# A change to a kernel

A Trainium2 kernel in raw Bass. Each change is traced through the code before it is run; then its result is given, and at the end why.

## The inputs

From the reference program:

~~~python
D_MODEL = 1024
BATCH = 1
SEQ = 256
DEPTH = 2
CHUNK = 128
N_SGU_GROUPS = 8
SGU_WIDTH = D_MODEL
SGU_GROUP = SGU_WIDTH // N_SGU_GROUPS
DIFF_HEAD_DIM = 64
N_DIFF_HEADS = D_MODEL // (2 * DIFF_HEAD_DIM)
DIFF_QK_WIDTH = N_DIFF_HEADS * 2 * DIFF_HEAD_DIM
DIFF_V_WIDTH = N_DIFF_HEADS * 2 * DIFF_HEAD_DIM
Q_BLOCK = 128
ROPE_THETA = 10000.0
N_BRANCH = 2
IN_WIDTH = 2 * SGU_WIDTH + 2 * DIFF_QK_WIDTH + DIFF_V_WIDTH + N_BRANCH * D_MODEL
SPLITS = [SGU_WIDTH, 2 * SGU_WIDTH, 2 * SGU_WIDTH + DIFF_QK_WIDTH,
          2 * SGU_WIDTH + 2 * DIFF_QK_WIDTH,
          2 * SGU_WIDTH + 2 * DIFF_QK_WIDTH + DIFF_V_WIDTH]
D_FF = 2816
ALPHA = (2.0 * DEPTH) ** 0.25
BETA = (8.0 * DEPTH) ** -0.25
LN_EPS = 1e-5
CHUNK_2 = 64
HEAD_DIM = 64
NORM_EPS = 1e-6
D_RWKV = D_MODEL // 2
N_RWKV_HEADS = D_RWKV // HEAD_DIM
D_CONV = D_MODEL // 2
CONV_WIDTH = 31
LORA_DECAY = 64
LORA_ICLR = 64
LORA_GATE = 128
GN_EPS = 1e-5 * HEAD_DIM
CONV_LN_EPS = 1e-5
N_C_LAYERS = DEPTH // 2
def setup_inputs(seed=0):
    out = dict(first_inputs(seed))
    for name, value in second_inputs(seed + 1).items():
        if name != "x":
            out[name + "_2"] = value
    return out
def setup_inputs(seed=0):
    import zlib
    import numpy as np
    out = dict(_drawn_inputs(seed))
    spreads = {}
    factors = {'gate_b': 8.0,
     'sgu_ln_g': 8.0,
     'sgu_ln_b': 8.0,
     'sgu_b': 8.0,
     'diff_ln_g': 8.0,
     'a_lnx_g_2': 4.812,
     'a_lnx_b_2': 3.525,
     'b_ln_g_2': 3.396,
     'b_ln_b_2': 3.613,
     'c_q_norm_g_2': 7.673,
     'c_k_norm_g_2': 8.0}
    for name, (base, spread) in spreads.items():
        noise = np.random.default_rng([zlib.crc32(name.encode()), seed]).standard_normal(out[name].shape)
        drawn = base * np.exp(spread * noise) if base else spread * noise
        out[name] = __import__('jax').numpy.asarray(drawn.astype(out[name].dtype))
    for name, factor in factors.items():
        out[name] = (out[name] * factor).astype(out[name].dtype)
    return out
~~~

## The kernel

This version passes the check below. Parts that the changes do not touch are left out, as marked.

~~~python
import math
from contextlib import ExitStack
import numpy as np
import concourse.bass as bass
import concourse.mybir as mybir
P = 128
T = 256
TB = T // P
D = 1024
KT = D // P
FF = 2816
STEP = 256
# ... lines 13 to 15 left out
HALF = 512
SLOTS = 6
UNIT = 2048
# ... lines 19 to 23 left out
HD = 64
# ... lines 25 to 31 left out
CONV = 31
# ... lines 33 to 39 left out
class Counts:
# ... lines 41 to 47 left out
    def next(self, name, k=1):
        self.count(name, k)
        return self.so_far(name)
    def hold(self):
        self.engine.sem_inc(self.held, 1)
# ... lines 53 to 58 left out
def program(nc, a, out):
# ... lines 60 to 69 left out
    arena = sb("arena", [P, 15360])
    assert nc.sbuf_base == arena_at + 4 * 15360
    wf = [sb(f"wf{s}", [P, UNIT])[:, :] for s in range(4)]
# ... lines 73 to 77 left out
    assert nc.sbuf_base == xT_at + 2 * 4 * KT * T
# ... lines 79 to 83 left out
    assert nc.sbuf_base == hT_at + 2 * 4 * 2 * T
# ... lines 85 to 89 left out
    scale = mhalf[:, P:P + 1]
# ... lines 91 to 95 left out
    bank = [ctx.enter_context(nc.psum_tensor(f"bank{i}", [P, HALF], f32)) for i in range(8)]
    def part(at, *shape):
        n = int(np.prod(shape))
        assert at + n <= 15360
        v = arena[:, at:at + n]
        if len(shape) == 2:
            return v.rearrange("p (a b) -> p a b", a=shape[0])
        if len(shape) == 3:
            return v.rearrange("p (a b c) -> p a b c", a=shape[0], b=shape[1])
        if len(shape) == 4:
            return v.rearrange("p (a b c d) -> p a b c d", a=shape[0], b=shape[1], c=shape[2])
        return v
    def over(name, at, *shape):
        return nc.alloc_sbuf_tensor_at(name, [P, *shape], f32r, offset=arena_at + 4 * at)
    for s, (f_at, h_at, l_at) in enumerate(((4096, 6144, 8192), (0, 10240, 12288)), 4):
        wf.append(part(f_at, UNIT))
# ... lines 112 to 142 left out
    dgain = part(14992, P)
    negm_f, identb_f = part(15120, P), part(15248, 64)
    negm_wide, identb = negm_f.bitcast(bf16), identb_f.bitcast(bf16)
    negm = negm_wide[:, P:T]
    yq = [y[:, i // 2, (i % 2) * HALF:(i % 2 + 1) * HALF] for i in range(4)]
    C11, C21, C12, C22 = yq
    part_v, part_1, part_5 = C21, C12, C22
    sumA = wf[5].rearrange("p (j k t) -> p j k t", j=4, k=4)
    sumA_h, sumA_l = (t[5].rearrange("p (j k t) -> p j k t", j=4, k=4) for t in (wh, wl))
    SUM1, SUM2, SUM3, SUM4 = range(4)
    bankX, bankY, bankZ = (bank[i][:, :] for i in (4, 5, 7))
    names = []
    def new(*ns):
        names.extend(ns)
    new("held", "start_ld", "const_ld", "x1_ld", "first_ld", "first_hi", "first_lo", "half", "pre_var", "pre_rstd")
    for s in range(SLOTS):
        new(f"ld{s}", f"hi{s}", f"lo{s}", f"used{s}")
    new("up", "pb", "h_silu", "h_ready", "ht_tr", "ht_hi", "ht_ready")
    new("tr", "xt_hi", "xt_ready", "x_ready", "gen0", "gen1")
    new("var", "rstd", "gains_ld", "dve", "act", "pool")
    new("sgu_ld", "v_ready", "sgw_tr", "sgw_ready", "sgu_mm", "ha_ready")
    new("rope", "rope_tr", "qk_ready")
    new("s_ready0", "s_ready1", "smax", "e_ready", "a_ready", "a_tr", "aT_ready", "o_ready", "o_out")
    new("o_sq", "hb_ready", "gate_on", "m_ready", "small_in", "small_out", "squared", "out_st")
    new("sq", "x_new", "done", "head_var", "head_rstd", "c_ld", "sel_ready", "cumT_ready", "eT1_tr", "eT1_ready")
# ... lines 168 to 174 stand in the diff
    SEM = {n: ctx.enter_context(nc.semaphore(n)) for n in names}
    block = ctx.enter_context(nc.Block())
    def bcast_row(ap, n):
        return bass.AP(tensor=ap.tensor, offset=ap.offset, ap=[[0, P], [1, n]])
    kq, kp = part(0, TB, RW), part(1024, TB, RW)
    k_new = part(2048, TB, RW)
    mu_lora, mu_k = part(3072, LORA), part(3328, RW)
    g_t = part(3072, TB, RW)
    kk = part(4096, TB, RW)
# ... lines 184 to 191 stand in the diff
    convw_rows = part(10240, RW)
    r_t = part(11264, TB, RW)
    glu = part(11264, TB, RW)
    rv_t = part(12288, TB, RW)
    cgate = part(12288, TB, RW)
    iclr_base, mu_r = part(13312, RW), part(13824, RW)
    decay_base = part(14336, RW)
    convw = part(14848, 4, 32)
    conv_b = part(14336, RW)
    k_grams = [part(at, 4, 2, P) for at in (0, 1024, 4096, 5120)]
    b_grams = [part(at, 4, P) for at in (10240, 10752, 8192, 8704)]
    w_s = part(13312, TB, RW)
    u_s = part(2048, TB, RW)
    y_rwkv = part(6144, TB, RW)
    y_conv = part(7168, TB, RW)
    y_sq = part(9216, TB, RW)
    yflat = y[:, :, :].rearrange("p b n -> p (b n)")
    def two(t):
        return t.rearrange("p (b n) -> p b n", b=TB)
    lora_q, lora_p, lora_m = (two(yflat[:, j * 512:(j + 1) * 512]) for j in range(3))
    loraT = yflat[:, 1536:2048].rearrange("p (w t) -> p w t", w=2)
    gluT = yflat[:, 0:4 * (CONV - 1 + T)].rearrange("p (c t) -> p c t", c=4)
    conv_g = yflat[:, 1152:1152 + RW]
    lora_up = hid[:, :, :].rearrange("p b n -> p (b n)")
    gate_up = sil[:, :, :].rearrange("p b n -> p (b n)")
    lnx_g, lnx_b = lora_up, gate_up
    k_k, k_a = (nc.alloc_sbuf_tensor_at(f"row{j}", [P, RW], f32, offset=hT_at + 4 * RW * j)[:, :] for j in range(2))
    mu_v, r_k = k_k, k_a
    gflat = gains[:, :, :].rearrange("p a n -> p (a n)")
    pair_t, pair_m = gflat[:, 0:P], gflat[:, P:2 * P]
    merge_m = [pair_m] + [gflat[:, (2 + m) * P:(2 + m) * P + HD] for m in range(5)]
    gram_m = gflat[:, 8 * P:10 * P].rearrange("p (w t) -> p w t", w=2)
    cum_in, cum_ex = gflat[:, 10 * P:11 * P], gflat[:, 11 * P:12 * P]
    tot_m = gflat[:, 12 * P:12 * P + 2]
    h_sum, h_rstd, bonus = (gflat[:, 1544 + 16 * j:1560 + 16 * j] for j in range(3))
    tot_s = gflat[:, 1592:1596]
    state = k_k.rearrange("p (q n) -> p q n", q=4)
    N_t, D_t, DT_t, Z_t = ([wf[s][:, g * HALF:(g + 1) * HALF].rearrange("p (a t) -> p a t", a=4) for g in range(4)]
                           for s in (0, 3, 2, 1))
    rows_T = [nc.alloc_sbuf_tensor_at(f"rows_T{b}", [P, 4, 4, P], f32, offset=xT_at + 4 * KT * T * b) for b in range(TB)]
# ... lines 232 to 238 stand in the diff
        return 2 * (i // 12) + i % 2
    def merge_level(i):
        return i % 12 // 2 + 1
    def blocks(b, w=0):
        return bank[b][:, 4 * HD * w:4 * HD * (w + 1)].rearrange("p (a t) -> p a t", a=4)
    def heads(t):
        return t.rearrange("p (h n) -> p h n", n=HD)
    def per_head(t):
        return t.rearrange("p (h a) -> p h a", a=1).broadcast_to([P, RH, HD])
    def both(t):
        return t.rearrange("p (a n) -> p a n", a=1).broadcast_to([P, TB, t.shape[1]])
    def four(t):
        return t.rearrange("p (a n) -> p a n", a=1).broadcast_to([P, 4, P])
    fqkT = part(0, 2, 8, T)
    fval = part(4096, TB, D)
    fgate = part(6144, TB, D)
    fsq_k = [fgate[:, b, HALF:D] for b in range(TB)]
    sel = part(12288, FOX, P)
    fe_t = part(12288, 2, 384)
    feT = part(13056, 2, 3, P)
    fatt = [part(13824 + 16 * q, 16) for q in range(2)]
    cum = hTh[0][0:SEL, 0, :]
    cumh, cuml = hTh[0][0:FOX, 0, :], hTh[0][32:32 + FOX, 0, :]
    fbias = part(14368, 1)[0:FOX, :]
    ones_c = part(14400, 1)[0:FOX, :]
# ... lines 264 to 271 left out
    def _(sp):
        c = Counts(sp, SEM["held"])
        def load(s, *pieces, to=None):
            sp.wait_ge(SEM[f"lo{s}"], c.so_far(f"lo{s}"))
            c.count(f"lo{s}")
            for dst, src in pieces:
                sp.dma_start(dst, src).then_inc(SEM[to or f"ld{s}"], 16)
        def rows(w):
            return w.rearrange("(k p) n -> p k n", p=P)
        def up_unit(w1, w3, j, s, h, to=None):
            dst = wf[s].rearrange("p (k n) -> p k n", k=4)
# ... lines 283 to 287 left out
        def down(w2, j, s=2):
            load(s, (wf[s].rearrange("p (k n) -> p k n", k=2), rows(w2[ds(j * STEP, STEP), :])))
        def half_panel(w, col, s, h):
            load(s, (wf[s].rearrange("p (k n) -> p k n", k=4), rows(w)[:, 4 * h:4 * h + 4, ds(col, HALF)]))
# ... lines 292 to 294 left out
        def ffn(w1, w3, w2, led=False, next_led=False, first=False):
            if first:
                sp.wait_ge(SEM["lo4"], c.so_far("lo4"))
                c.count("lo4")
                for w, m in ((w1, 0), (w3, 1)):
                    sp.dma_start(wf[4].rearrange("p (k n) -> p k n", k=4)[:, 2:4, m * STEP:(m + 1) * STEP],
                                 rows(w)[:, 2:4, 0:STEP]).then_inc(SEM["ld4"], 16)
                up_unit(w1, w3, 0, 5, 1)
            elif not led:
# ... lines 304 to 310 left out
            for i in range(BODIES):
# ... lines 312 to 330 left out
                sp.wait_ge(SEM["lo3"], c.so_far("lo3"))
# ... lines 332 to 336 left out
                sp.wait_ge(SEM["lo3"], c.so_far("lo3"))
                down(w2, jd, 2)
            down(w2, STEPS - 1, 3)
        def constants_in():
            for dst, src in ((mhalf[:, :], a["c_mhalf"]), (cs, a["c_rope"]), (tri, a["c_tri"]), (laminit, a["c_laminit"]),
                             (negm_f, a["c_negm"]), (identb_f, a["c_identb"])):
                sp.dma_start(dst, src).then_inc(SEM["const_ld"], 16)
        sp.dma_start(x[:, 0, :], a["x"][0, 0:P, :]).then_inc(SEM["start_ld"], 16)
        sp.dma_start(ident[:, :], a["c_ident"]).then_inc(SEM["start_ld"], 16)
        sp.dma_start(x[:, 1, :], a["x"][0, P:T, :]).then_inc(SEM["x1_ld"], 16)
        for n in STARTED:
            sp.sem_inc(SEM[n], 1)
        for l in range(DEPTH):
# ... lines 350 to 353 left out
                panel(w_in, n * HALF, pair)
            panel(w_br[0], 0, 0)
            panel(w_in, 13 * HALF, 1)
            panel(w_br[0], HALF, 1)
            for p in range(2):
                panel(w_br[1], p * HALF, p)
            sp.wait_ge(SEM["hb_ready"], c.next("hb_ready", TB))
            up_unit(w1[1], w3[1], 0, 4, 0)
            for p in range(2):
                panel(w_out, p * HALF, p)
            up_unit(w1[1], w3[1], 0, 5, 1)
            ffn(w1[1], w3[1], w2[1], True)
        w1, w3, w2 = a["ffn_w_gate_2"], a["ffn_w_up_2"], a["ffn_w_down_2"]
        ffn(w1[0, 0], w3[0, 0], w2[0, 0])
        wa = a["a_w_in_2"][0]
        panel(wa, 3 * HALF, 2)
        panel(wa, HALF, 0)
        panel(wa, 4 * HALF, 1)
        load(0, (wf[0].rearrange("p (k n) -> p k n", k=KT), rows(wa)[:, :, 2560:2816]))
        half_panel(wa, 0, 1, 0)
        half_panel(wa, 0, 2, 1)
        half_panel(wa, 2 * HALF, 3, 0)
        half_panel(wa, 2 * HALF, 1, 1)
        w_ab = a["ab_w_out_2"][0]
        half_panel(w_ab, 0, 0, 0)
        half_panel(w_ab, HALF, 2, 1)
        half_panel(w_ab, HALF, 3, 0)
        half_panel(w_ab, 0, 1, 1)
        sp.wait_ge(SEM["dt_mm"], c.next("dt_mm", 24))
        up(w1[0, 1], w3[0, 1], 1, 0)
        sp.wait_ge(SEM["y_mm"], c.next("y_mm", TB))
        up(w1[0, 1], w3[0, 1], 0, 4)
        ffn(w1[0, 1], w3[0, 1], w2[0, 1], led=True, next_led=True)
        ffn(w1[1, 0], w3[1, 0], w2[1, 0])
        wc = a["c_w_in_2"][0]
        panel(wc, 0, 2)
        panel(wc, D, 0)
        panel(wc, 2 * D, 1)
        load(4, (wf[4][:, 0:KT * FOX].rearrange("p (k n) -> p k n", k=KT), rows(wc)[:, :, 4 * D:4 * D + FOX]))
        for col, pair in ((HALF, 0), (D + HALF, 1), (2 * D + HALF, 0), (3 * D, 0), (3 * D + HALF, 1)):
            panel(wc, col, pair)
        for p in range(2):
            panel(a["c_w_out_2"][0], (1 - p) * HALF, p)
        sp.wait_ge(SEM["hb_ready"], c.next("hb_ready", 2 * TB))
        ffn(w1[1, 1], w3[1, 1], w2[1, 1])
        for b in range(TB):
            sp.wait_ge(SEM["done"], c.next("done"))
            sp.dma_start(out[0].rearrange("(b p) n -> p b n", p=P)[:, b, :], x[:, b, :]).then_inc(SEM["out_st"], 16)
        sp.wait_ge(SEM["out_st"], c.next("out_st", 16 * TB))
    @block.gpsimd
    def _(pool):
        c = Counts(pool, SEM["held"])
        def gains_load(*rows_):
            for i, r in enumerate(rows_):
                pool.dma_start(gains[:, i, :], bcast_row(r, D)).then_inc(SEM["gains_ld"], 16)
        def power(dst, src, n, got, to):
            pool.wait_ge(SEM[got], c.next(got))
# ... lines 411 to 486 left out
        shift(kp, kq, "prev1_ld")
        for dst, src in ((convw_rows[0:31, :], a["b_conv_w_2"][0]), (convw_rows[31:32, :], a["b_conv_b_2"]),
                         (mu_r, bcast_row(mu[0:1, 0:RW], RW))):
            pool.dma_start(dst, src).then_inc(SEM["ab_ld"], 16)
        pool.wait_ge(SEM["kk_ready"], c.next("kk_ready"))
        pool.dma_start(mu_v, bcast_row(mu[0:1, 2 * RW:3 * RW], RW)).then_inc(SEM["late_ld"], 16)
        power(h_rstd, h_sum, 16, "head_var", "head_rstd")
        pool.wait_ge(SEM["k_new"], c.next("k_new"))
        pool.wait_ge(SEM["g_ready"], c.next("g_ready", TB))
        for dst, src in ((r_k, bcast_row(a["a_r_k_2"].rearrange("o h n -> o (h n)"), RW)),
                         (conv_g, bcast_row(a["b_ln_g_2"], RW)), (conv_b, bcast_row(a["b_ln_b_2"], RW)),
                         (lnx_g, bcast_row(a["a_lnx_g_2"], RW)), (lnx_b, bcast_row(a["a_lnx_b_2"], RW))):
            pool.dma_start(dst, src).then_inc(SEM["late_ld"], 16)
        shift(kp, kq, "prev0_ld")
        def product(dst, s0, s1, op=ALU.mult):
            pool.tensor_tensor(dst, s0, s1, op).then_inc(SEM["made"], 1)
            pool.wait_ge(SEM["made"], c.next("made"))
        shift(kp, kq, "prev1_ld")
        pool.wait_ge(SEM["late_ld"], c.next("late_ld", 16 * 6))
        pool.wait_ge(SEM["rk_ready"], c.next("rk_ready"))
        product(r_t, r_t, k_new)
        pool.tensor_tensor(r_t, r_t, both(r_k), ALU.mult).then_inc(SEM["rk_made"], 1)
        def weight(j):
            return convw[:, 2:4, j:j + 1].broadcast_to([P, 2, T])
        pool.wait_ge(SEM["gluT_ready"], c.next("gluT_ready", TB))
        pool.wait_ge(SEM["cw_ready"], c.next("cw_ready"))
# ... lines 513 to 521 stand in the diff
            product(heads(r_t[:, b, :]), heads(rv_t[:, b, :]), per_head(bonus[:, 8 * b:8 * b + 8]))
        product(r_t, r_t, both(lnx_b), ALU.add)
        product(r_t, r_t, g_t)
        pool.tensor_tensor(g_t, g_t, both(lnx_g), ALU.mult).then_inc(SEM["post_made"], 1)
        power(h_rstd[:, 0:8], h_sum[:, 0:8], 8, "head_var", "head_rstd")
        for b in range(TB):
            norm(b)
        power(h_rstd[:, 8:16], h_sum[:, 8:16], 8, "head_var", "head_rstd")
        pool.wait_ge(SEM["ya_ready"], c.next("ya_ready", TB))
        two_norms(0, 3, 0, 4)
        two_norms(0, 5, 1, 0)
        loads = [(fbias, a["c_forget_bias_2"].rearrange("o d -> d o")), (ones_c, a["c_ones"][0:FOX, 0:1])]
        for w, n in enumerate(("c_q_norm_g_2", "c_k_norm_g_2")):
            for m in range(2):
                loads.append((qk_gain[m * HD:(m + 1) * HD, w:w + 1], a[n].rearrange("o d -> d o")))
        for dst, src in loads:
            pool.dma_start(dst, src).then_inc(SEM["c_ld"], 16)
        two_norms(1, 1, 1, 2)
        def head_norms():
            for b in range(TB):
                power(frs[:, b, :], fss[:, b, :], 8, "head_var", "head_rstd")
        pool.wait_ge(SEM["used5"], c.next("used5", 7))
        pool.dma_start(sel[0:SEL, :, :], a["c_sel"]).then_inc(SEM["c_ld"], 16)
        head_norms()
        head_norms()
        pool.wait_ge(SEM["c_ld"], c.next("c_ld", 16 * 7))
# ... lines 548 to 555 left out
    def _(act):
        c = Counts(act, SEM["held"])
        def prep(s, dmas=1):
# ... lines 559 to 561 left out
            act.activation(wh[s], wf[s], ACT.Copy).then_inc(SEM[f"hi{s}"], 1)
        def take_x(b, banks=(6, 7)):
            for r in range(2):
                act.wait_ge(SEM["tr"], c.next("tr"))
                act.activation(xTh[:, 4 * r:4 * r + 4, b * P:(b + 1) * P],
                               bank[banks[r]][:, :].rearrange("p (k t) -> p k t", k=4), ACT.Copy).then_inc(SEM["xt_hi"], 1)
        def cast(s, src):
            act.wait_ge(SEM[f"used{s}"], c.so_far(f"used{s}"))
            c.count(f"used{s}")
            act.activation(wh[s], src, ACT.Copy).then_inc(SEM[f"hi{s}"], 1)
        def snapshot(to, s):
            act.wait_ge(SEM[f"used{s}"], c.so_far(f"used{s}"))
            act.activation(to, bankX, ACT.Copy).then_inc(SEM["snap"], 1)
# ... lines 575 to 584 left out
        def take_hidden(b, i):
            act.wait_ge(SEM["ht_tr"], c.next("ht_tr"))
            act.activation(hTh[i][:, :, b * P:(b + 1) * P],
                           bank[6][:, :].rearrange("p (k t) -> p k t", k=2)[:, :, b * P:(b + 1) * P], ACT.Copy)\
# ... lines 589 to 622 left out
        def take_both(i, bk=6):
            act.wait_ge(SEM["ht_tr"], c.next("ht_tr"))
            act.activation(hTh[i][:, :, :], bank[bk][:, :].rearrange("p (k t) -> p k t", k=2), ACT.Copy)\
               .then_inc(SEM["ht_hi"], 1)
        def first_head():
            for w, m in (("ffn_w1", 0), ("ffn_w3", 1)):
                act.dma_start(wf[4].rearrange("p (k n) -> p k n", k=4)[:, 0:2, m * STEP:(m + 1) * STEP],
# ... lines 630 to 636 left out
            act.activation(wh[4][:, 0:half], wf[4][:, 0:half], ACT.Copy).then_inc(SEM["first_hi"], 1)
            act.wait_ge(SEM["ld4"], c.next("ld4", 32))
            act.activation(wh[4][:, half:UNIT], wf[4][:, half:UNIT], ACT.Copy).then_inc(SEM["hi4"], 1)
# ... lines 640 to 642 left out
            act.activation(wh[5][:, 0:half], wf[5][:, 0:half], ACT.Copy).then_inc(SEM["first_hi"], 1)
            act.activation(wh[5][:, half:UNIT], wf[5][:, half:UNIT], ACT.Copy).then_inc(SEM["hi5"], 1)
# ... lines 645 to 658 left out
        def ffn(before, after):
# ... lines 660 to 663 left out
            for i in range(BODIES):
                if i == 0:
# ... lines 666 to 668 left out
                    cast(5, wf[5])
# ... lines 670 to 684 left out
                cast(3, wf[4])
                act.wait_ge(SEM["used1"], c.so_far("used1"))
                silus()
                cast(1, wf[1])
                cast(0, wf[0])
# ... lines 690 to 695 left out
                cast(2, wf[3])
                snapshot(part_v, 3)
                act.wait_ge(SEM["t_made"], c.next("t_made"))
                cast(3, wf[2])
# ... lines 700 to 767 left out
        for l in range(DEPTH):
# ... lines 769 to 783 left out
            def take_panel(n):
                for b in range(TB):
                    act.wait_ge(SEM["rope_tr"], c.next("rope_tr"))
                    act.activation(qkT[:, n // 2, 4 * (n % 2):4 * (n % 2) + 4, b * P:(b + 1) * P],
                                   bank[6 + b][:, :].rearrange("p (h t) -> p h t", h=4), ACT.Copy,
                                   scale=HD ** -0.5 if n < 2 else 1.0).then_inc(SEM["qk_ready"], 1)
# ... lines 790 to 794 left out
            evac(3, 1, lambda b, t: act.activation(val[:, b, 0:HALF], t, ACT.Copy))
            take_panel(3)
            preps(1)
            evac(1, 0, lambda b, t: act.activation(val[:, b, HALF:D], t, ACT.Copy))
# ... lines 799 to 807 left out
            def take_turned():
                act.wait_ge(SEM["a_tr"], c.next("a_tr"))
                act.activation(aT, bank[6][:, 0:384].rearrange("p (k t) -> p k t", k=3), ACT.Copy).then_inc(SEM["aT_ready"], 1)
            def take_output(h):
# ... lines 812 to 817 left out
                act.activation(y[:, :, h * P:(h + 1) * P], bank[7][:, 0:T].rearrange("p (b e) -> p b e", b=TB), ACT.Copy)\
# ... lines 819 to 859 left out
        for b in range(TB):
            ins = act.activation(glu[:, b, 0:256], bank[2 * b + 1][:, 256:512], ACT.Copy)
# ... lines 862 to 871 left out
        act.activation(loraT, bank[4][:, :].rearrange("p (w t) -> p w t", w=2), ACT.Copy).then_inc(SEM["loraT_ready"], 1)
        act.wait_ge(SEM["used3"], c.so_far("used3"))
        for b in range(TB):
            act.activation(glu[:, b, 256:512], bank[2 * b + 1][:, 0:256], ACT.Copy)
# ... lines 876 to 878 left out
        act.activation(convw, bank[5][:, 0:P].rearrange("p (c j) -> p c j", c=4), ACT.Copy).then_inc(SEM["cw_ready"], 1)
        prep(2)
        def lora_out(b):
# ... lines 882 to 885 left out
            act.activation(g_t[:, b, :], bank[4][:, :], ACT.Copy).then_inc(SEM["g_ready"], 1)
# ... lines 887 to 893 left out
        for b in range(TB):
            act.wait_ge(SEM["cum_mm"], c.next("cum_mm"))
            act.activation(rho[:, b, :], bank[6 + b][:, :], ACT.Exp, scale=DECAY).then_inc(SEM["exp_ready"], 1)
            act.activation(kappa[:, b, :], bank[6 + b][:, :], ACT.Exp, scale=-DECAY).then_inc(SEM["exp_ready"], 1)
        for b in range(TB):
            act.wait_ge(SEM["cum_mm"], c.next("cum_mm"))
            act.activation(alpha[:, b, :], bank[4 + b][:, :], ACT.Exp, scale=DECAY).then_inc(SEM["exp_ready"], 1)
        prep(0)
        prep(1)
        for b in range(TB):
            act.wait_ge(SEM["glu_tr"], c.next("glu_tr"))
            act.activation(gluT[:, :, CONV - 1 + b * P:CONV - 1 + (b + 1) * P],
                           bank[6 + b][:, :].rearrange("p (c t) -> p c t", c=4), ACT.Copy).then_inc(SEM["gluT_ready"], 1)
        act.wait_ge(SEM["tot_mm"], c.next("tot_mm"))
        act.activation(tot_s, bank[4][:, 0:4], ACT.Exp, scale=DECAY).then_inc(SEM["tot_ready"], 1)
        prep(2)
        def take_rows(g, w, bk):
            act.wait_ge(SEM["rows_tr"], c.next("rows_tr"))
            q = 2 * (g % 2)
            act.activation(rows_T[g // 2][:, q:q + 2, w:4:2, :],
                           bank[bk][:, :].rearrange("p (q w t) -> p q w t", q=2, w=2), ACT.Copy).then_inc(SEM["rows_ready"], 1)
        def merge_copied(i):
            act.wait_ge(SEM["dt_mm"], c.next("dt_mm"))
            if merge_level(i) < 6:
                act.activation(D_t[merge_group(i)][:, :, 0:HD], blocks(d_bank[i % 2], 0), ACT.Copy).then_inc(SEM["d_ready"], 1)
            dst, src = DT_t[merge_group(i)], blocks(d_bank[i % 2], 1)
            if merge_level(i) < 5:
                ins = act.activation(dst[:, :, HD:P], src, ACT.Copy)
            elif merge_level(i) == 5:
                act.activation(dst[0:HD, :, 0:HD], src[0:HD, :, :], ACT.Copy)
                ins = act.activation(dst[HD:P, :, HD:P], src[HD:P, :, :], ACT.Copy)
            else:
                ins = act.activation(dst[0:HD, :, HD:P], src[0:HD, :, :], ACT.Copy)
            ins.then_inc(SEM["dt_ready"], 1)
        def taken(dst, b, bk, got, to):
            act.wait_ge(SEM[got], c.next(got))
            act.activation(dst[:, b, :], bank[bk][:, :], ACT.Copy).then_inc(SEM[to], 1)
        for g in (0, 2):
            take_rows(g, ROW_A, 4 + g)
        prep(3)
        for g in (1, 3):
            take_rows(g, ROW_A, 4 + g)
        prep(1)
        for g in range(2):
            take_rows(g, ROW_R, 6 + g)
        for g in range(2, 4):
            take_rows(g, ROW_R, 4 + g)
# ... lines 941 to 948 stand in the diff
            if i == 15:
                taken(u_s, 0, 2, "u_mm", "u_ready")
            if i == 21:
                taken(w_s, 1, 0, "w_mm", "w_ready")
        def silu_conv(b):
            act.wait_ge(SEM["conv_n"], c.next("conv_n"))
            act.activation(y_conv[:, b, :], y_conv[:, b, :], ACT.Silu).then_inc(SEM["yb_ready"], 1)
        def y_squares(b):
            act.wait_ge(SEM["yc_ready"], c.next("yc_ready"))
            act.activation(y_sq[:, b, :], y_rwkv[:, b, :], ACT.Square).then_inc(SEM["yc_sq"], 1)
        def out_x(b, r, bk):
            act.wait_ge(SEM["tr"], c.next("tr"))
            act.activation(xTh[:, 4 * r:4 * r + 4, b * P:(b + 1) * P], bank[bk][:, :].rearrange("p (k t) -> p k t", k=4), ACT.Copy)\
               .then_inc(SEM["xt_hi"], 1)
        y_squares(0)
        taken(u_s, 1, 4, "u_mm", "u_ready")
        silu_conv(0)
        out_x(0, 1, 6)
        silu_conv(1)
        y_squares(1)
        out_x(0, 0, 4)
        out_x(1, 1, 7)
        out_x(1, 0, 5)
        c.count("gen1", 3)
        c.count("gen0", 3)
# ... lines 974 to 982 left out
        def norm_in(s, at, half, squares=fsq):
            act.wait_ge(SEM[f"used{s}"], c.so_far(f"used{s}"))
            for b in range(TB):
                ins = act.activation(y[:, b, half * HALF:(half + 1) * HALF], bank[2 * b + at][:, :], ACT.Copy)
# ... lines 987 to 990 left out
        def take_heads(w, half, banks=(6, 7)):
            for b in range(TB):
                act.wait_ge(SEM["rope_tr"], c.next("rope_tr"))
                act.activation(fqkT[:, w, 4 * half:4 * half + 4, b * P:(b + 1) * P],
                               bank[banks[b]][:, :].rearrange("p (h t) -> p h t", h=4), ACT.Copy, scale=qk_gain[:, w:w + 1])\
                   .then_inc(SEM["qk_ready"], 1)
        def half_x(b, r, bk):
            act.wait_ge(SEM["tr"], c.next("tr"))
            act.activation(xTh[:, 4 * r:4 * r + 4, b * P:(b + 1) * P], bank[bk][:, :].rearrange("p (k t) -> p k t", k=4), ACT.Copy)\
# ... lines 1000 to 1013 left out
        def take_turned():
            act.wait_ge(SEM["a_tr"], c.next("a_tr"))
            act.activation(feT[:, 0, :, :], bank[6][:, 0:384].rearrange("p (k t) -> p k t", k=3), ACT.Copy)\
# ... lines 1017 to 1021 left out
        act.activation(wh[4][:, 0:KT * FOX], wf[4][:, 0:KT * FOX], ACT.Copy).then_inc(SEM["hi4"], 1)
# ... lines 1023 to 1026 left out
        act.activation(fabs, fabs, ACT.Exp, scale=-1.0).then_inc(SEM["act"], 1)
# ... lines 1028 to 1030 left out
        evac(3, 0, lambda b, t: act.activation(fval[:, b, 0:HALF], t, ACT.Copy))
# ... lines 1032 to 1049 left out
        evac(1, 0, lambda b, t: act.activation(fval[:, b, HALF:D], t, ACT.Copy))
# ... lines 1051 to 1079 left out
    def _(dve):
        c = Counts(dve, SEM["held"])
        def low(s):
# ... lines 1083 to 1085 left out
            dve.tensor_tensor(wl[s], wf[s], wh[s].bitcast(f32), ALU.subtract).then_inc(SEM[f"lo{s}"], 1)
# ... lines 1087 to 1219 left out
        def first_head(half):
            cols = UNIT // 2
            def low_halves(s):
                dve.wait_ge(SEM["first_hi"], c.next("first_hi"))
                dve.tensor_tensor(wl[s][:, 0:cols], wf[s][:, 0:cols], wh[s][:, 0:cols].bitcast(f32), ALU.subtract)\
# ... lines 1225 to 1228 left out
                dve.tensor_tensor(wl[s][:, cols:UNIT], wf[s][:, cols:UNIT], wh[s][:, cols:UNIT].bitcast(f32), ALU.subtract)\
# ... lines 1230 to 1272 left out
        def ffn(before, after, half, first=False):
# ... lines 1274 to 1277 left out
            for i in range(BODIES):
# ... lines 1279 to 1295 left out
                dve.tensor_tensor(wf[0], wf[1], wf[4], ALU.subtract).then_inc(SEM["t_made"], 1)
                dve.wait_ge(SEM["b22_ld"], c.next("b22_ld", 32))
                dve.tensor_tensor(wf[1], wf[3], wf[1], ALU.subtract).then_inc(SEM["t_made"], 1)
                dve.wait_ge(SEM["t_made"], c.next("t_made", 2))
                dve.tensor_tensor(wf[4], wf[1], wf[4], ALU.add).then_inc(SEM["t_made"], 1)
# ... lines 1301 to 1303 left out
                dve.tensor_tensor(wf[2], wf[2], wf[4], ALU.subtract).then_inc(SEM["t_made"], 1)
                low_of(3, wf[4])
                low_of(1, wf[1])
                low_of(0, wf[0])
# ... lines 1308 to 1314 left out
                low_of(2, wf[3])
                low_of(3, wf[2])
# ... lines 1317 to 1545 left out
        def unmixed(dst, mu, at, s=None):
# ... lines 1547 to 1587 left out
        dve.memset(gluT[:, :, 0:CONV - 1], 0.0).then_inc(SEM["dve"], 1)
        c.count("dve")
        dve.tensor_tensor(glu, glu, cgate, ALU.mult).then_inc(SEM["glu_ready"], 1)
        c.count("glu_ready")
        low(3)
        dve.wait_ge(SEM["sag_ready"], c.next("sag_ready", 4))
        settle(dve.scalar_tensor_tensor(kq, beta, -1.0, both(k_a), ALU.add, ALU.mult))
        dve.scalar_tensor_tensor(k_new, kq, 1.0, k_new, ALU.add, ALU.mult).then_inc(SEM["k_new"], 1)
        dve.tensor_tensor(beta, kk, beta, ALU.mult).then_inc(SEM["dve"], 1)
        dve.wait_ge(SEM["dve"], c.next("dve"))
        dve.wait_ge(SEM["exp_ready"], c.next("exp_ready", 6))
        dve.scalar_tensor_tensor(alpha, kk, small_scale, alpha, ALU.mult, ALU.mult)
        settle(dve.scalar_tensor_tensor(beta, beta, -1.0, kappa, ALU.mult, ALU.mult))
        dve.tensor_tensor(kappa, k_new, kappa, ALU.mult).then_inc(SEM["ab_ready"], 1)
        low(0)
        dve.wait_ge(SEM["gluT_ready"], c.next("gluT_ready", TB))
        c.count("gen1")
        unmixed(r_t, mu_r, 1, 2)
        low(1)
        settle(mixed_in(r_t, kp, "prev0_ld"))
        dve.scalar_tensor_tensor(rho, r_t, small_scale, rho, ALU.mult, ALU.mult).then_inc(SEM["rk_ready"], 1)
        low(2)
        low(3)
        dve.wait_ge(SEM["late_ld"], c.next("late_ld", 16 * 6))
        def masked(dst, bk, mask, got, to):
            dve.wait_ge(SEM[got], c.next(got))
            dve.tensor_tensor(dst, bank[bk][:, :].rearrange("p (a t) -> p a t", a=4), four(mask), ALU.mult).then_inc(SEM[to], 1)
# ... lines 1615 to 1632 stand in the diff
            for q in range(2):
                masked(N_t[g + q], start_bank[g + q], gram_m[:, 0, :], "gram_mm", "gram_ready")
            for q in range(2):
                with_identity(g + q, q + 1)
            c.count("gram_ready", 2)
        dve.wait_ge(SEM["used1"], c.so_far("used1"))
        low(1)
        for g in range(4):
            masked(D_t[g], start_bank[g], pair_m, "turned", "d0_ready")
        dve.wait_ge(SEM["cw_ready"], c.next("cw_ready"))
        dve.wait_ge(SEM["lo1"], c.so_far("lo1"))
        def take_gram(f):
            kind, n = FILLS[f]
            dve.wait_ge(SEM["gram_mm"], c.next("gram_mm"))
            o = bank[fill_bank[f % 2]][:, :]
            if kind == "key":
                dve.tensor_tensor(k_grams[n // 2][:, 2 * (n % 2):2 * (n % 2) + 2, :, :],
                                  o.rearrange("p (a w t) -> p a w t", a=2, w=2),
                                  gram_m.rearrange("p (a w) t -> p a w t", a=1).broadcast_to([P, 2, 2, P]), ALU.mult)\
                   .then_inc(SEM["gram_made"], 1)
            else:
                dve.tensor_tensor(b_grams[n], o.rearrange("p (a t) -> p a t", a=4), four(gram_m[:, 1, :]), ALU.mult)\
                   .then_inc(SEM["gram_made"], 1)
        def centred(b):
            dve.wait_ge(SEM["y_mm"], c.next("y_mm"))
            s, o = h_sum[:, 8 * b:8 * b + 8], bank[2 + b][:, :]
            settle(dve.tensor_reduce(s, heads(o), X, ALU.add))
            settle(dve.tensor_scalar(s, s, -1.0 / HD, None, ALU.mult))
            dve.tensor_tensor(heads(y_rwkv[:, b, :]), heads(o), per_head(s), ALU.add).then_inc(SEM["yc_ready"], 1)
        def first_state():
            for o in range(2):
                dve.memset(state[o * HD:(o + 1) * HD, :, (1 - o) * HD:(2 - o) * HD], 0.0)
            dve.wait_ge(SEM["s_mm"], c.next("s_mm"))
            dve.wait_ge(SEM["tot_ready"], c.next("tot_ready"))
            for o in range(2):
                f = slice(o * HD, (o + 1) * HD)
                ins = dve.scalar_tensor_tensor(state[f, :, f], bank[0][f, 0:256].rearrange("p (q n) -> p q n", q=4),
                                               1.0 / small_scale, tot_s[f, :].rearrange("p (q a) -> p q a", a=1).broadcast_to([HD, 4, HD]),
# ... lines 1671 to 1678 stand in the diff
            if merge_level(i) < 6:
                ins = dve.tensor_tensor(dst, src, merge_m[merge_level(i)].rearrange("p (a n) -> p a n", a=1).broadcast_to([P, 4, HD]),
                                        ALU.mult)
            else:
                ins = dve.tensor_copy(dst[HD:P, :, :], src[HD:P, :, :])
            ins.then_inc(SEM["zp_ready"], 1)
        j = 0
        for i in range(24):
            merged(i)
            if i == 1:
                c.count("gen0")
                unmixed(rv_t, mu_v, 0)
            if i == 3:
                mixed_in(rv_t, kp, "prev1_ld").then_inc(SEM["v_in"], 1)
                dve.wait_ge(SEM["v_in"], c.next("v_in"))
            if i == 23:
                centred(0)
# ... lines 1696 to 1708 stand in the diff
                take_gram(i - 3)
                take_gram(i - 2)
        def spread(b):
            dve.wait_ge(SEM["yc_sq"], c.next("yc_sq"))
            s = h_sum[:, 8 * b:8 * b + 8]
            settle(dve.tensor_reduce(s, heads(y_sq[:, b, :]), X, ALU.add))
            dve.tensor_scalar(s, s, 1.0 / HD, GN_EPS, ALU.mult, ALU.add).then_inc(SEM["head_var"], 1)
        def gated_y(b):
            t = y_rwkv[:, b, :]
            dve.wait_ge(SEM["head_rstd"], c.next("head_rstd"))
            settle(dve.tensor_tensor(heads(t), heads(t), per_head(h_rstd[:, 8 * b:8 * b + 8]), ALU.mult))
            settle(dve.tensor_tensor(t, t, g_t[:, b, :], ALU.mult))
            dve.tensor_tensor(t, t, r_t[:, b, :], ALU.add).then_inc(SEM["ya_ready"], 1)
        def conv_stats(b):
            settle(dve.bn_stats(stats[:, 0, :], bank[6 + b][:, :]))
            c.hold()
            settle(dve.bn_aggr(mv[:, b, :], stats[:, 0, :]))
            dve.tensor_scalar(ve[:, b:b + 1], mv[:, b, 1:2], LN_EPS, None, ALU.add).then_inc(SEM["var"], 1)
            settle(dve.scalar_tensor_tensor(y_conv[:, b, :], bank[6 + b][:, :], mv[:, b, 0:1], conv_g, ALU.subtract, ALU.mult))
        def out_x(b, r, bk):
            dve.wait_ge(SEM["xt_hi"], c.next("xt_hi"))
            at = slice(4 * r, 4 * r + 4), slice(b * P, (b + 1) * P)
            dve.tensor_tensor(xTl[:, at[0], at[1]], bank[bk][:, :].rearrange("p (k t) -> p k t", k=4),
                              xTh[:, at[0], at[1]].bitcast(f32), ALU.subtract).then_inc(SEM["xt_ready"], 1)
            c.count("xt_ready")
# ... lines 1734 to 1812 left out
        at = slice(0, KT * FOX)
        dve.tensor_tensor(wl[4][:, at], wf[4][:, at], wh[4][:, at].bitcast(f32), ALU.subtract).then_inc(SEM["lo4"], 1)
# ... lines 1815 to 1900 left out
    def _(pe):
# ... lines 1902 to 1924 left out
        def free(at, taken=True):
# ... lines 1926 to 1975 left out
        def product(s, lhs, o, start, freed=None):
            pe.wait_ge(SEM[f"lo{s}"], c.next(f"lo{s}"))
            for q, (lh, ll) in enumerate(lhs):
                r = slice(q * HALF, (q + 1) * HALF)
                ins = pe.matmul(o, lh, wh[s][:, r], start=start and q == 0, stop=False, skip_group_check=not start)
                if freed and q == 0:
                    ins.then_inc(SEM[freed], 1)
                pe.matmul(o, lh, wl[s][:, r], start=False, stop=False, skip_group_check=not start)
                ins = pe.matmul(o, ll, wh[s][:, r], start=False, stop=q == 3, skip_group_check=not start)
            ins.then_inc(SEM[f"used{s}"], 1)
# ... lines 1986 to 1995 left out
        def busy(n, bk, t):
            for _ in range(n):
# ... lines 1998 to 2058 left out
        def ffn(src, ready, nxt):
# ... lines 2060 to 2063 left out
            for i in range(BODIES):
# ... lines 2065 to 2082 left out
                product(4, A(0, 0), bankX, True)
                product(2, A(0, 1), bankY, True)
# ... lines 2085 to 2087 left out
                product(3, A_sum(SUM2), bankX, False)
                product(1, A_sum(SUM3), bankZ, True)
                pe.wait_ge(SEM["snap"], c.next("snap"))
                product(0, A_sum(SUM1), bankX, False)
                both_down(4, 0)
                pe.wait_ge(SEM["snap"], c.next("snap"))
                product(2, A_sum(SUM4), bankX, False)
                pe.wait_ge(SEM["c_made"], c.next("c_made", 2))
                product(3, A(1, 1), bankZ, False, "used5" if i == BODIES - 1 else None)
# ... lines 2097 to 2152 left out
        for l in range(DEPTH):
# ... lines 2154 to 2229 left out
            for _ in range(2):
# ... lines 2231 to 2238 left out
            for _ in range(2):
# ... lines 2240 to 2247 left out
            for _ in range(2):
# ... lines 2249 to 2255 left out
            for _ in range(2):
# ... lines 2257 to 2260 left out
            for _ in range(2):
# ... lines 2262 to 2270 left out
            for _ in range(2):
# ... lines 2272 to 2287 left out
        for ct in range(4):
            ins = pe.transpose(bank[5][:, ct * 32:(ct + 1) * 32], convw_rows[0:32, ct * P:(ct + 1) * P], ident[0:32, 0:32])
# ... lines 2290 to 2310 left out
        pe.wait_ge(SEM["cw_ready"], c.next("cw_ready"))
        pe.wait_ge(SEM["g_ready"], c.next("g_ready"))
        pe.wait_ge(SEM["sag_ready"], c.next("sag_ready", 4))
        for at, m in ((6, cum_in), (4, cum_ex)):
# ... lines 2315 to 2319 left out
        for b in range(TB):
            for ct in range(4):
                ins = pe.transpose(bank[6 + b][:, ct * P:(ct + 1) * P], glu[:, b, ct * P:(ct + 1) * P], ident[:, :])
# ... lines 2323 to 2329 left out
        pe.wait_ge(SEM["gluT_ready"], c.next("gluT_ready", TB))
        pe.wait_ge(SEM["tot_ready"], c.next("tot_ready"))
        def turn_rows(g, pair, bk):
# ... lines 2333 to 2336 left out
            ins.then_inc(SEM["rows_tr"], 1)
# ... lines 2338 to 2348 left out
        for b in range(TB):
            pe.wait_ge(SEM["rows_ready"], c.next("rows_ready", 3 - 2 * b))
            for q in range(4):
                for o in range(2):
                    ins = pe.matmul(bank[start_bank[2 * b + o]][:, q * P:(q + 1) * P], row(b, 2 * q + o, ROW_B),
                                    row(b, 2 * q + o, ROW_A), start=True, stop=True)
                    if q == 3:
                        ins.then_inc(SEM["gram_mm"], 1)
# ... lines 2357 to 2359 left out
        for g in range(4):
            pe.wait_ge(SEM["n_ready"], c.next("n_ready"))
            for i in range(4):
                ins = pe.transpose(bank[start_bank[g]][:, i * P:(i + 1) * P], N_t[g][:, i, :], ident[:, :])
            ins.then_inc(SEM["turned"], 1)
        for g in range(2, 4):
            pe.wait_ge(SEM["rows_ready"], c.next("rows_ready"))
            turn_rows(g, (rho, kappa), 4 + g)
        def two_fills(f):
# ... lines 2369 to 2374 left out
            for i in range(steps):
                for k in range(2):
# ... lines 2377 to 2384 left out
                    if i == steps - 1:
                        ins.then_inc(SEM["gram_mm"], 1)
# ... lines 2387 to 2393 left out
        def z_products(i):
            g, level = merge_group(i), merge_level(i)
            if level > 1:
                pe.wait_ge(SEM["d_ready"], c.next("d_ready"))
# ... lines 2398 to 2403 left out
            ins.then_inc(SEM["z_mm"], 1)
# ... lines 2405 to 2408 left out
        def merge_products(i):
            g = merge_group(i)
            pe.wait_ge(SEM["zp_ready"], c.next("zp_ready"))
            if i > 1:
                pe.wait_ge(SEM["dt_ready"], c.next("dt_ready"))
# ... lines 2414 to 2421 left out
            ins.then_inc(SEM["dt_mm"], 1)
# ... lines 2423 to 2448 left out
        def first_block_out(step):
# ... lines 2450 to 2453 left out
            elif step == 1:
                solved(0, 2)
            elif step == 2:
# ... lines 2457 to 2459 left out
            elif step == 3:
                key_values(0, 2, 1, True, False)
                updates_out(0, 2)
            elif step == 4:
# ... lines 2464 to 2469 left out
        pe.wait_ge(SEM["rows_ready"], c.next("rows_ready", 2))
# ... lines 2471 to 2487 left out
        pe.wait_ge(SEM["dt_ready"], c.next("dt_ready", 2))
        solved(1, 4)
        pe.wait_ge(SEM["conv_done"], c.next("conv_done", 2))
        for b in range(TB):
            for ct in range(4):
                ins = pe.transpose(bank[6 + b][:, ct * P:(ct + 1) * P], conv_o[:, ct, b * P:(b + 1) * P], ident[:, :])
# ... lines 2494 to 2651 left out
        for _ in range(2):
# ... lines 2653 to 2674 left out
    before, up_to = r[:, None] < r[None, :], r[:, None] <= r[None, :]
# ... lines 2676 to 2712 left out
~~~

## The check

Each version is built for the chip and then run in the instruction-level simulator with its race detector on. The run must end, and the outputs must be finite and agree with the reference within bounds. A version can fail by a data race, a semaphore race, a deadlock, NaN or inf, wrong values, a read of memory that it has not written, or a refusal by the build. The simulator fills memory that was never written with NaN and refuses most reads of bytes that still belong to an earlier tile.

## Change 1, to the kernel above

~~~diff
--- before.py
+++ after.py
@@ -168,7 +168,7 @@
     new("mu_ld", "ab_ld", "late_ld", "q_ready", "prev0_ld", "prev1_ld", "lmix", "lora_ready", "lora_tr", "loraT_ready", "ups_mm", "za_ready")
     new("sag_ready", "g_ready", "cum_mm", "exp_ready", "tot_mm", "tot_ready", "kk_ready", "k_new", "ab_ready", "rk_ready")
     new("cw_tr", "cw_ready", "glu_ready", "glu_tr", "gluT_ready", "conv_done", "convT", "conv_n", "yb_ready", "v_in")
-    new("rows_tr", "rows_ready", "gram_mm", "gram_ready", "n_ready", "turned", "z_mm", "zp_ready", "d_ready", "dt_mm", "dt_ready")
+    new("rows_tr", "rows_ready", "gram_mm", "gram_ready", "n_ready", "turned", "z_mm", "zp_ready", "tap_made", "d_ready", "dt_mm", "dt_ready")
     new("w_mm", "w_ready", "u_mm", "u_ready", "s_mm", "state_in", "y_mm", "yc_ready", "yc_sq", "ya_ready")
     new("b12_ld", "b22_ld", "t_made", "snap", "c_made")
     new("made", "gram_made", "d0_ready", "dt0_mm", "dt0_ready", "rk_made", "bonus_done", "post_made")
@@ -184,8 +184,8 @@
     sig = part(5120, TB, RW)
     beta = part(6144, TB, RW)
     conv_o = part(7168, 4, T)
-    tap_o = part(6656, 2, T)
-    POOL_TAPS = 21
+    tap_o = [part(at, 2, T) for at in (6144, 6656)]
+    SUMS_AHEAD = 3
     rho = part(8192, TB, RW)
     kappa = part(9216, TB, RW)
     alpha = part(10240, TB, RW)
@@ -232,7 +232,7 @@
     ROW_A, ROW_R, ROW_B, ROW_K = range(4)
     start_bank, first_dt, z_bank, fill_bank = (1, 3, 4, 5), (6, 7, 4, 5), (1, 3), (0, 2)
     d_bank = (4, 6)
-    conv_sums = [bank[b][:, :].rearrange("p (c t) -> p c t", c=2) for b in (5, 7)]
+    conv_sum = bank[5][:, :].rearrange("p (c t) -> p c t", c=2)
     FILLS = [(kind, 4 * b + n if kind == "key" else 2 * b + n) for b in range(TB) for kind, order in (("beta", (0, 1)), ("key", (0, 2, 1, 3)))
              for n in order]
     def merge_group(i):
@@ -513,9 +513,9 @@
         pool.wait_ge(SEM["gram_ready"], c.next("gram_ready", 4))
         product(conv_o[:, 2:4, :], gluT[:, 2:4, 0:T], weight(0))
         product(conv_o[:, 2:4, :], conv_o[:, 2:4, :], weight(CONV), ALU.add)
-        for j in range(1, POOL_TAPS):
-            product(tap_o, gluT[:, 2:4, j:j + T], weight(j))
-            product(conv_o[:, 2:4, :], conv_o[:, 2:4, :], tap_o, ALU.add)
+        for j in range(1, CONV):
+            pool.wait_ge(SEM["tap_made"], c.next("tap_made"))
+            product(conv_o[:, 2:4, :], conv_o[:, 2:4, :], tap_o[j % 2], ALU.add)
         pool.sem_inc(SEM["conv_done"], 1)
         pool.wait_ge(SEM["bonus_done"], c.next("bonus_done"))
         for b in range(TB):
@@ -941,8 +941,21 @@
         for g in range(4):
             act.wait_ge(SEM["dt0_mm"], c.next("dt0_mm"))
             act.activation(DT_t[g], bank[first_dt[g]][:, :].rearrange("p (a t) -> p a t", a=4), ACT.Copy).then_inc(SEM["dt0_ready"], 1)
+        def tap_products(j):
+            if j > 2:
+                act.wait_ge(SEM["made"], SUMS_AHEAD + j - 2)
+            for o in range(2):
+                ins = act.activation(tap_o[j % 2][:, o, :], gluT[:, 2 + o, j:j + T], ACT.Copy, scale=convw[:, 2 + o, j:j + 1])
+            ins.then_inc(SEM["tap_made"], 1)
+        act.wait_ge(SEM["gluT_ready"], TB)
+        act.wait_ge(SEM["cw_ready"], 1)
+        taps_made = 1
         for i in range(24):
             merge_copied(i)
+            if 0 < i < 21:
+                for _ in range(1 + i % 2):
+                    tap_products(taps_made)
+                    taps_made += 1
             if i == 13:
                 taken(w_s, 0, 0, "w_mm", "w_ready")
                 act.wait_ge(SEM["rk_made"], c.next("rk_made"))
@@ -1615,18 +1628,15 @@
         def with_identity(g, behind):
             dve.wait_ge(SEM["gram_ready"], c.so_far("gram_ready") + behind)
             dve.tensor_tensor(N_t[g], N_t[g], four(ident[:, :]), ALU.add).then_inc(SEM["n_ready"], 1)
-        def tap(w, j):
-            for o in range(2):
-                ct, total = 2 * w + o, conv_sums[w][:, o, :]
+        def tap(j):
+            for ct in range(2):
                 dve.wait_ge(SEM["dve"], c.so_far("dve") - 1)
                 if j == 0:
-                    ins = dve.tensor_scalar(total, gluT[:, ct, 0:T], convw[:, ct, 0:1], convw[:, ct, CONV:CONV + 1],
+                    ins = dve.tensor_scalar(conv_sum[:, ct, :], gluT[:, ct, 0:T], convw[:, ct, 0:1], convw[:, ct, CONV:CONV + 1],
                                             ALU.mult, ALU.add)
-                elif j == POOL_TAPS and w == 1:
-                    ins = dve.tensor_scalar(total, gluT[:, ct, j:j + T], convw[:, ct, j:j + 1], None, ALU.mult)
                 else:
-                    ins = dve.scalar_tensor_tensor(conv_o[:, ct, :] if (w, j) == (0, CONV - 1) else total, gluT[:, ct, j:j + T],
-                                                   convw[:, ct, j:j + 1], total, ALU.mult, ALU.add)
+                    ins = dve.scalar_tensor_tensor((conv_sum if j < CONV - 1 else conv_o)[:, ct, :], gluT[:, ct, j:j + T],
+                                                   convw[:, ct, j:j + 1], conv_sum[:, ct, :], ALU.mult, ALU.add)
                 ins.then_inc(SEM["dve"], 1)
                 c.count("dve")
         for g in (0, 2):
@@ -1671,8 +1681,7 @@
                                                ALU.mult, ALU.mult)
             ins.then_inc(SEM["state_in"], 1)
         def taps_at(i):
-            return 0 if i < 2 or i > 20 else 3 if i in (4, 6, 8) else 2
-        TAPS = [(0, j) for j in range(CONV)] + [(1, j) for j in range(POOL_TAPS, CONV)]
+            return 0 if i < 2 or i > 19 else 1 if i < 12 and i % 2 else 2
         def merged(i):
             dve.wait_ge(SEM["z_mm"], c.next("z_mm"))
             dst, src = Z_t[merge_group(i)][:, :, 0:HD], blocks(z_bank[i % 2])
@@ -1696,13 +1705,12 @@
             if i == 21:
                 first_state()
             for _ in range(taps_at(i)):
-                tap(*TAPS[j])
+                tap(j)
                 j += 1
             if i == 21:
-                assert j == len(TAPS)
+                assert j == CONV
                 dve.wait_ge(SEM["dve"], c.so_far("dve"))
-                dve.wait_ge(SEM["conv_done"], c.next("conv_done"))
-                dve.tensor_tensor(conv_o[:, 2:4, :], conv_sums[1], conv_o[:, 2:4, :], ALU.add).then_inc(SEM["conv_done"], 1)
+                dve.sem_inc(SEM["conv_done"], 1)
                 dve.wait_ge(SEM["rk_made"], c.next("rk_made"))
                 dve.tensor_reduce(bonus, r_t.rearrange("p b (h n) -> p (b h) n", n=HD), X, ALU.add).then_inc(SEM["bonus_done"], 1)
             if i % 2 and 0 <= i - 3 < len(FILLS):
~~~

### Trace

1. The hunks, in the order of the diff.
 - Names: a new semaphore `tap_made`.
 - Buffers: `tap_o` was one [2, 256] view at 6656. It becomes two views, at 6144 and 6656. `POOL_TAPS` goes and `SUMS_AHEAD = 3` comes.
 - PSUM: `conv_sums` over banks 5 and 7 becomes `conv_sum` over bank 5.
 - Pool: taps 1..30 of channels 2, 3 are only added. The products now come from elsewhere, and each add waits on `tap_made`.
 - Activation queue: `tap_products(j)` writes `tap_o[j % 2]`, called for 0 < i < 21 in the merge loop.
 - Vector `tap(j)`: channels 0, 1 only, in bank 5, with the last tap into `conv_o`.
 - Vector `taps_at`: new schedule, and `TAPS` goes.
 - Vector at i == 21: the wait on `conv_done` and the add over `conv_o[:, 2:4]` go. A `dve.sem_inc(SEM["conv_done"], 1)` replaces them.

2. Trip counts. On the Activation queue, i = 1..20 gives 2 for each of ten odd trips and 1 for each of ten even trips, 30 in all. i = 1 does j = 1, 2; i = 2 does j = 3; i = 19 does j = 28, 29; i = 20 does j = 30. Pool's `range(1, CONV)` takes 30. On the Vector side, i = 2..19: five odd trips below 12 give 5, five even ones give 10, and 12..19 give 16, so 31 = `CONV`. The assert holds and the counts agree.

3. Does `made` >= SUMS_AHEAD + j - 2 name the right add? The printed Pool products before the taps are `product(r_t, r_t, k_new)`, `weight(0)` and `weight(CONV)`, three. Add j raises `made` to 3 + j. For j = 3 the wait is 4, the end of add 1, the last reader of `tap_o[1]`. For j = 30 it is 31, add 28, the last reader of `tap_o[0]`. Slot reuse between these two engines closes. `product` is defined only just above those three; any `made` increment in lines 411 to 486 is unseen.

4. Can the two queues wait on each other for ever? Activation at j needs add j-2, and add j-2 needs product j-2, issued earlier. Pool's entry waits include `gram_ready` 4, produced by the Vector engine before its merge loop. Activation's stall in the merge delays `dt_ready`, but the add that it waits for needs, beyond Pool's entry waits, only products issued earlier on Activation's own queue. No cycle shows in the printed lines.

5. Operands. `activation(..., ACT.Copy, scale=convw[:, 2 + o, j:j + 1])` takes a [128,1] pointer scale, which the Trainium skill's ScalarE page allows for an ACTIVATE. `gluT` and `convw` are covered by the absolute waits `gluT_ready` >= TB and `cw_ready` >= 1. Columns 0..29 of `gluT` come from the Vector `memset`, issued before `glu_ready`; the PE transposes of `glu` feed `glu_tr`, which Activation waits for. The `tap_made` increment is on the second of two instructions on a strict FIFO queue. Legal.

6. The Vector chain. `so_far("dve") - 1` lets one earlier update stay in flight. The two channels alternate, so each update waits for the previous one of its own channel. Bank 5 was already used this way, and bank 7 is merely released.

7. `conv_done`. Pool adds 1 after its last product and the Vector engine adds 1 after its last tap; PE waits for 2 in `c.next("conv_done", 2)`. Both increments are needed to reach 2, in either order. PE's transposes of all four channels of `conv_o` are therefore covered. The semaphore closes, but the Vector engine itself no longer learns at i == 21 that Pool is finished.

8. Who else owns arena words 6144..7168? `beta = part(6144, TB, RW)` and `y_rwkv = part(6144, TB, RW)`. With RW = 512 (its line is left out; D_RWKV = 512), block 0 of each is 6144..6655, exactly `tap_o[0]`; block 1 is 6656..7167, exactly `tap_o[1]`.

9. `y_rwkv` against Pool. `centred(0)` at i == 23 ends with `dve.tensor_tensor(heads(y_rwkv[:, b, :]), ...)`, writing 6144..6655. Pool's add 30 reads `tap_o[0]`, the same words. Before the change the Vector engine waited at i == 21 for `conv_done`, so every Pool read was over. Is there still an order?
 - `rk_made` is incremented by Pool before the convolution, so it says nothing about add 30.
 - `z_mm` at i = 23 leads through PE to Activation's `d_ready`. That orders Activation's write of product 30 (trip 20), and through its wait add 28, but not adds 29 and 30.
 - `y_mm` for block 0 comes from PE. The only PE wait on `conv_done` that is printed stands after `solved(1, 4)`. The Vector engine takes `y_mm` for block 0 inside its merge loop, and `first_block_out` is the part that serves block 0; its issuing lines are left out, so the place of that matmul is inferred.
 - If it precedes the `conv_done` wait, nothing printed orders Pool's last read of `tap_o[0]` before the Vector write.

10. Block 1 of `y_rwkv`, by contrast, is written by `centred(1)`, whose call is not printed; add 29 reads `tap_o[1]`. No verdict rests on it.

11. `beta` against Activation. Rows of `alpha` and `beta` are transposed by PE and copied by `take_rows(g, ROW_A, ...)`, all four groups before the first tap product. That use is over. Is the untransposed `beta` read later? `first_state` takes `bank[0]` after `s_mm` at i == 21, as the state passed from block 0 to block 1. Such an update contracts over tokens, which lie on partitions only in the untransposed `beta[:, 0, :]` and `kappa[:, 0, :]`; `updates_out(0, 2)` is called at step 3, and its operands are left out. The old single `tap_o` sat on block 1 only, whose state goes nowhere. If block 0 of `beta` is read there, `tap_o[0]` is overwritten from trip 1 (j = 2) onward, and the products around the PE read are also unordered with it. This is a probable second fault, not a printed one.

12. Weighing. Counts, thresholds, operands and `conv_done` close. Words 6144..6655 do not: they are newly scratch through the merge loop, while the wait that kept `y_rwkv` behind Pool was removed. A probable read of `beta` block 0 lies in the same words, which would be met earlier as unordered accesses or show as wrong values. The forecast is a data race on the arena at 6144. The remaining chance of a pass rests on left-out PE lines placing the block 0 output after `conv_done` and not reading `beta`.

Verdict before the run: it fails with a data race (chance of passing: 13 in 100).

### Result

The version failed with a data race.

~~~text
RaceCondition: Single-core race (core 0)
WRITE(arena) without proper synchronization with prior op READ(arena) which is PE instruction #7436, but this WRITE is only synchronized with PE instructions through #7411.
Prior Instruction I-15866 :  PE Matmult out=[dt.float32@bank0_set:[[512, 64], [1, 64]]] in=[dt.float32@arena_set+2048:[[15360, 128], [1, 64]], dt.float32@arena_set+6144:[[15360, 128], [1, 64]]] start_tensor_calc=False stop_tensor_calc=False tile_size=(128, 64) tile_position=(0, 0) 
Current Instruction I-3294 : ACT Activation wait:S[made]>=27 out=[dt.float32@arena_set+6144:[[15360, 128], [1, 256]]] in=[dt.float32@y_set+598:[[2048, 128], [1, 256]], 0, dt.float32@arena_set+14938:[[15360, 128], [1, 1]], 0] func=ActivationFunctionType.Copy 
~~~

## Trying a fix

Step 11 already found this fault: the first operand of the PE Matmult at `arena_set+2048` is block 0 of `u_s`, the other at `arena_set+6144` is block 0 of `beta`, and the ACT write with `made` >= 27 is product j = 26 into `tap_o[0]`. Step 9's `y_rwkv` hazard needs closing too.

~~~diff
--- before.py
+++ after.py
@@ -185,5 +185,5 @@
     beta = part(6144, TB, RW)
     conv_o = part(7168, 4, T)
-    tap_o = [part(at, 2, T) for at in (6144, 6656)]
+    tap_o = [part(at, 2, T) for at in (6656, 13824)]
     SUMS_AHEAD = 3
     rho = part(8192, TB, RW)
@@ -963,4 +963,5 @@
                 taken(u_s, 0, 2, "u_mm", "u_ready")
             if i == 21:
+                act.wait_ge(SEM["made"], SUMS_AHEAD + CONV - 2)
                 taken(w_s, 1, 0, "w_mm", "w_ready")
         def silu_conv(b):
@@ -1669,4 +1670,6 @@
             settle(dve.tensor_reduce(s, heads(o), X, ALU.add))
             settle(dve.tensor_scalar(s, s, -1.0 / HD, None, ALU.mult))
+            if b == 1:
+                dve.wait_ge(SEM["made"], SUMS_AHEAD + CONV - 1)
             dve.tensor_tensor(heads(y_rwkv[:, b, :]), heads(o), per_head(s), ALU.add).then_inc(SEM["yc_ready"], 1)
         def first_state():
~~~

Even products go to 6656, the old scratch; odd ones to 13824, where `mu_r` is finished and block 1 of `w_s` arrives only at i == 21, now after add 29 (`made` 32). `centred(1)` waits for add 30 (33). Block 0 of `beta` and `y_rwkv` is untouched. Adds 29 and 30 need products that Activation issues in trips 19 and 20, before its new wait at i == 21, so no cycle shows. The risks are another user of 13824 or an ordering lost with the removed Vector wait, both in left-out lines. A pass is likely. Chance of passing: 84 in 100.

The patched version passed the check.

The run confirms the new places and the waits together; it was not made on a chip. The patch cures the fault: `beta` block 0 is scratch no longer. It keeps the split of the taps, but `taken(w_s, 1, ...)` now waits for add 29. "Step 9's `y_rwkv` hazard needs closing too" rests on left-out PE lines. So does whether the wait in `centred(1)` is needed.

## Why change 1 failed

Scratch may take words only when every reader of the value that they hold is ordered before the first scratch write, and the next owner's first write is ordered after the last scratch access. That follows from engines running unsynchronized except through semaphores. `made` counts Pool's own products and adds, so it orders Pool's reads of the scratch and not the reported PE read. Before the change, `tap_o` lay on block 1 of `beta` alone, and block 0 was left to PE.

The values were lost as well: j = 2 in trip 1 overwrites block 0 before `u_s` exists. A chip would be harmed by the overwritten operand (from the code; not run).

The trace in hindsight. The forecast was right, but the fault ranked first, `y_rwkv` block 0 against Pool's add 30 in step 9, is not the reported pair; the message leaves it untested. Step 11, marked only as "a probable second fault", holds the real cause. Steps 9 and 11 rested on left-out PE lines; the message bears out only the read of step 11. Step 10 was left open and stays so.

The trip counts of step 2 and the thresholds of step 3 hold.

The patched version has no scratch on 6144..6655, so neither fault can arise on those words.

To carry over. When scratch grows onto words that another name also covers, list every later reader of the value in each block, including matmuls that read the untransposed operand, and the next owner's first write. A semaphore that counts only the scratch's own consumer orders those readers that run on other engines only if the consumer had itself waited for them, directly or through other engines, before the counted increment.
